# Moving more tile pairs to the VectorE transpose path: pair schedule, cast lead and per-trip transpose quota

A Trainium2 kernel in Tile, reviewed for correctness before it was run.

## The reference

~~~python
import numpy as np
def setup_inputs():
    batch, m, k, n = 16, 512, 1024, 768
    return {
        "x": np.random.randn(batch, m, k).astype(np.float32),
        "weight": np.random.randn(k, n).astype(np.float32),
        "sub_value": np.random.randn(batch, m, n).astype(np.float32),
    }
def reference(x: np.ndarray, weight: np.ndarray, sub_value: np.ndarray) -> np.ndarray:
    return (np.matmul(x, weight) - sub_value).astype(np.float32)
import numpy as _np_drawn
_drawn = setup_inputs
def setup_inputs():
    _np_drawn.random.seed(147538502)
    return _drawn()
~~~

## The kernel before

This version passed the check below.

~~~python
from contextlib import ExitStack
import concourse.bass as bass
import concourse.tile as tile
from concourse import bass_utils, mybir
from concourse._compat import with_exitstack
from concourse.masks import make_identity
P = 128
Q = 32
F32 = mybir.dt.float32
F16 = mybir.dt.float16
S = 8
G = 4
XA, SA, OA = 3, 2, 2
TA = 2
CA = 2
LEAD_DVE = 7
PER = 4
HEAD = 3
ON_DVE = frozenset(range(18, 60, 6))
HEAD_TRANSFERS = [('x', 0, 1), ('w', 0, 0), ('x', 1, 1), ('w', 1, 0), ('x', 2, 1), ('w', 2, 0), ('w', 3, 0), ('x', 3, 1), ('s', 0, 1), ('x', 4, 1), ('s', 1, 1), ('x', 5, 1), ('s', 2, 1), ('x', 6, 1), ('s', 3, 1), ('x', 7, 1), ('x', 8, 2), ('s', 4, 2), ('x', 10, 2), ('s', 6, 2)]
@with_exitstack
def kernel_body(
    ctx: ExitStack,
    tc: tile.TileContext,
    x: bass.AP,
    weight: bass.AP,
    sub_value: bass.AP,
    out: bass.AP,
):
    nc = tc.nc
    keep = tc.keep_in_program_order
    x_flat = x.flatten_outer_dims()
    sub_flat = sub_value.flatten_outer_dims()
    out_flat = out.flatten_outer_dims()
    M_TOT, K = x_flat.shape
    _, N = weight.shape
    n_mt = M_TOT // P
    n_g = n_mt // G
    NS = N // 2
    KW = K // 2
    n_c = KW // P
    x_s = x_flat.rearrange("(s p j) k -> s p j k", p=P, j=S)
    sub_s = sub_flat.rearrange("(s p j) n -> s p j n", p=P, j=S)
    out_s = out_flat.rearrange("(s p j) n -> s p j n", p=P, j=S)
    w_c = weight.rearrange("(c p r) n -> c p r n", p=P, r=2)
    def rows(view, mi, n):
        return view[mi // S][:, mi % S : mi % S + n]
    const_pool = ctx.enter_context(tc.tile_pool(name="const", bufs=1))
    w_pool = ctx.enter_context(tc.tile_pool(name="w_pool", bufs=1))
    x_pool = ctx.enter_context(tc.tile_pool(name="x_pool", bufs=4))
    x16_pool = ctx.enter_context(tc.tile_pool(name="x16_pool", bufs=CA + 2))
    xt_pool = ctx.enter_context(tc.tile_pool(name="xt_pool", bufs=TA + 3))
    x16p_pool = ctx.enter_context(tc.tile_pool(name="x16p_pool", bufs=2))
    xtp_pool = ctx.enter_context(tc.tile_pool(name="xtp_pool", bufs=2))
    so_pool = ctx.enter_context(tc.tile_pool(name="so_pool", bufs=7))
    psum_t_pool = ctx.enter_context(tc.tile_pool(name="psum_t", bufs=2, space=bass.MemoryType.PSUM))
    psum_o_pool = ctx.enter_context(tc.tile_pool(name="psum_o", bufs=3, space=bass.MemoryType.PSUM))
    ident = const_pool.tile([P, P], F32)
    make_identity(nc, ident)
    w_sb = w_pool.tile([P, n_c, 2, N], F16)
    x_t, so_t, x16_t, xt_t, ps_t, po_t = {}, {}, {}, {}, {}, {}
    def load_w(c):
        st = so_pool.tile([P, 2, N], F32, name="w_stage", tag="so_tile")
        keep(nc.sync.dma_start(out=st, in_=w_c[c]))
        for r in range(2):
            keep(nc.vector.tensor_copy(out=w_sb[:, c, r], in_=st[:, r]))
    def load_x(mi, n):
        g, j = divmod(mi, G)
        if j == 0:
            x_t[g] = x_pool.tile([P, G, K], F32, name="x_tile")
        keep(nc.sync.dma_start(out=x_t[g][:, j : j + n], in_=rows(x_s, mi, n)))
    def load_sub(mi, n):
        g, j = divmod(mi, G)
        if j == 0:
            so_t[g] = so_pool.tile([P, G, N], F32, name="so_tile")
        keep(nc.sync.dma_start(out=so_t[g][:, j : j + n], in_=rows(sub_s, mi, n)))
    def store(mi, n):
        g, j = divmod(mi, G)
        keep(nc.sync.dma_start(out=rows(out_s, mi, n), in_=so_t[g][:, j : j + n]))
    def cast(mi):
        g, j = divmod(mi, G)
        first = mi - mi % 2
        if first in ON_DVE:
            if mi == first:
                x16_t["pair", mi] = x16p_pool.tile([P, 2, K], F16, name="x16p_tile")
            keep(nc.scalar.copy(out=x16_t["pair", first][:, mi - first], in_=x_t[g][:, j]))
            return
        x16_t[mi] = x16_pool.tile([P, K], F16, name="x16_tile")
        keep(nc.scalar.copy(out=x16_t[mi], in_=x_t[g][:, j]))
    def transposes(mi):
        def one(c):
            def f():
                if c == 0:
                    ps_t[mi] = psum_t_pool.tile([P, K], F16, name="psum_t")
                keep(nc.tensor.transpose(
                    ps_t[mi].bitcast(F32)[:, c * P : (c + 1) * P],
                    x16_t[mi].bitcast(F32)[:, c * P : (c + 1) * P],
                    ident,
                ))
                if c == n_c - 1:
                    xt_t[mi] = xt_pool.tile([P, K], F16, name="xt_tile")
                    keep(nc.scalar.copy(out=xt_t[mi], in_=ps_t.pop(mi)))
                    x16_t.pop(mi)
            return f
        return [one(c) for c in range(n_c)]
    def transposes_dve(mi):
        x16 = x16_t.pop(("pair", mi)).bitcast(F32).rearrange("p j (c q) -> p (j c) q", c=n_c)
        xt_p = xtp_pool.tile([P, 2, K], F16, name="xtp_tile")
        xt_t[mi], xt_t[mi + 1] = xt_p[:, 0], xt_p[:, 1]
        xt = xt_p.bitcast(F32).rearrange("p j (c m) -> p (j c) m", c=n_c)
        def one(a, b):
            def f():
                keep(nc.vector.transpose(
                    xt[b * Q : (b + 1) * Q, :, a * Q : (a + 1) * Q],
                    x16[a * Q : (a + 1) * Q, :, b * Q : (b + 1) * Q],
                ))
            return f
        return [one(a, b) for a in range(P // Q) for b in range(P // Q)]
    def matmuls(mi, c):
        if c == 0:
            po_t[mi] = psum_o_pool.tile([P, 2, 512], F32, name="psum_o")
        for r in range(2):
            for h in range(2):
                keep(nc.tensor.matmul(
                    po_t[mi][:, h, :NS],
                    xt_t[mi][:, 2 * P * c + r : 2 * P * (c + 1) : 2],
                    w_sb[:, c, r, h * NS : (h + 1) * NS],
                    start=(c == 0 and r == 0),
                    stop=(c == n_c - 1 and r == 1),
                ))
    def finish(mi):
        g, j = divmod(mi, G)
        o = so_t[g][:, j].rearrange("p (h n) -> p h n", h=2)
        keep(nc.vector.tensor_tensor(
            out=o, in0=po_t.pop(mi)[:, :, :NS], in1=o, op=mybir.AluOpType.subtract
        ))
    for kind, at, n in HEAD_TRANSFERS:
        {"w": lambda: load_w(at), "x": lambda: load_x(at, n), "s": lambda: load_sub(at, n)}[kind]()
    idle_w = const_pool.tile([P, P], F16)
    idle_x = const_pool.tile([P, 512], F16)
    nc.vector.memset(idle_w, 0.0)
    nc.vector.memset(idle_x, 0.0)
    idle_o = psum_o_pool.tile([P, 2, 512], F32, name="psum_o")
    def idle(n):
        for _ in range(n):
            keep(nc.tensor.matmul(idle_o[:, 0], idle_w, idle_x, start=True, stop=True))
    def lead(mi):
        return LEAD_DVE if mi - mi % 2 in ON_DVE else TA + CA
    def transpose_tile(mi):
        for f in transposes(mi):
            f()
    idle(13)
    cast(0)
    transpose_tile(0)
    idle(5)
    matmuls(0, 0)
    cast(1)
    transpose_tile(1)
    idle(4)
    matmuls(0, 1)
    matmuls(1, 0)
    matmuls(1, 1)
    cast(2)
    transpose_tile(2)
    idle(3)
    matmuls(0, 2)
    matmuls(1, 2)
    for c in range(3):
        matmuls(2, c)
    cast(3)
    transpose_tile(3)
    for mi in range(HEAD):
        matmuls(mi, 3)
        finish(mi)
    for mi in range(HEAD + 1, HEAD + TA):
        cast(mi)
        transpose_tile(mi)
    for mi in range(HEAD + TA, n_mt):
        if mi - lead(mi) < HEAD:
            cast(mi)
    waiting = []
    for mi in range(HEAD, n_mt):
        g, j = divmod(mi, G)
        if j == 0 or mi == HEAD:
            if g + XA < n_g:
                load_x((g + XA) * G, G)
            if g + SA < n_g:
                load_sub((g + SA) * G, G)
            if g >= OA:
                store((g - OA) * G, G)
        t = mi + TA
        tr = transposes(t) if t < n_mt and t - t % 2 not in ON_DVE else []
        for c in range(n_c):
            matmuls(mi, c)
            if tr:
                tr[c]()
        for t in range(mi, n_mt):
            if t - lead(t) == mi:
                cast(t)
        finish(mi)
        if mi + LEAD_DVE - 1 in ON_DVE:
            waiting += transposes_dve(mi + LEAD_DVE - 1)
        for f in waiting[:PER]:
            f()
        del waiting[:PER]
    for g in range(n_g - OA, n_g - 1):
        store(g * G, G)
    store(n_mt - G, G - 2)
    store(n_mt - 2, 1)
    store(n_mt - 1, 1)
_INS = ['x', 'weight', 'sub_value']
_OUTS = [((16, 512, 768), 'float32')]
def kernel(**inputs):
    import numpy as _np
    import concourse.bacc as _bacc
    import concourse.tile as _tile
    from concourse import mybir as _mybir
    from concourse.bass_utils import run_bass_kernel_spmd as _run
    nc = _bacc.Bacc("TRN2", target_bir_lowering=False, num_devices=1)
    arrays, args = {}, []
    for name in _INS:
        a = _np.ascontiguousarray(inputs[name])
        if a.dtype.kind in "iu":
            a = a.astype(_np.int64)
        arrays[f"in_{name}_dram"] = a
        args.append(nc.dram_tensor(f"in_{name}_dram", a.shape, _mybir.dt.from_np(a.dtype), kind="ExternalInput").ap())
    for i, (shape, dtype) in enumerate(_OUTS):
        dt = _mybir.dt.from_np(_np.dtype(dtype))
        args.append(nc.dram_tensor(f"out_{i}_dram", shape, dt, kind="ExternalOutput").ap())
    with _tile.TileContext(nc) as tc:
        kernel_body(tc, *args)
    r = _run(nc, [arrays], core_ids=[0])
    got = tuple(r.results[0][f"out_{i}_dram"] for i in range(len(_OUTS)))
    return got[0]
~~~

## The change

The kernel computes `x @ weight - sub_value` over 64 row tiles. It transposes most x tiles on TensorE and some pairs on VectorE in 32×32 blocks. The change sends every second pair from tile 20 through tile 57 down the VectorE path, ten pairs instead of seven, to take work off TensorE and the PSUM evacuation. Casts for these pairs start eight tiles ahead instead of seven, and their block transposes are spread more thinly, three per trip, so that VectorE keeps up with the subtractions.

~~~diff
--- before.py
+++ after.py
@@ -12,12 +12,12 @@
 G = 4
 XA, SA, OA = 3, 2, 2
 TA = 2
 CA = 2
-LEAD_DVE = 7
-PER = 4
+LEAD_DVE = 8
+PER = 3
 HEAD = 3
-ON_DVE = frozenset(range(18, 60, 6))
+ON_DVE = frozenset(range(20, 60, 4))
 HEAD_TRANSFERS = [('x', 0, 1), ('w', 0, 0), ('x', 1, 1), ('w', 1, 0), ('x', 2, 1), ('w', 2, 0), ('w', 3, 0), ('x', 3, 1), ('s', 0, 1), ('x', 4, 1), ('s', 1, 1), ('x', 5, 1), ('s', 2, 1), ('x', 6, 1), ('s', 3, 1), ('x', 7, 1), ('x', 8, 2), ('s', 4, 2), ('x', 10, 2), ('s', 6, 2)]
 @with_exitstack
 def kernel_body(
     ctx: ExitStack,
~~~

## The check

The check is the build for the chip, then a run in the instruction-level simulator with its race detector on. The run must end, and the outputs must be finite and agree with the reference within bounds. The ways it can end:

A. it passes
B. a data race: two accesses to the same memory (SBUF, PSUM or DRAM) that nothing orders, a PSUM bank conflict among them
C. a semaphore race: a wait that different increments can meet, or an increment or clear that is not ordered with a wait and can change what the wait sees
D. deadlock or hang: instructions wait on each other for ever, whether the build finds the cycle, the simulator stops, or the run times out
E. NaN or inf turns up in an output or on the way
F. wrong values: finite, but they differ from the reference by more than the check allows
G. a read of memory that was never written or still holds another tile's data, or an access out of bounds
H. the build refuses the kernel: no space, an operand or instruction that the hardware rules do not allow, or a check of the builder such as low-precision accumulation
I. the chip stops the program with an error

## The review, before the run

**Transpose quota.** `transposes_dve` returns 16 closures per pair. The Trainium skill's "VectorE: DVE Perf Modes" page limits a VectorE transpose to 32×32 blocks, so all 16 are needed. `if mi + LEAD_DVE - 1 in ON_DVE` now fires at mi = 13, 17, 21, …, 49, once every 4 trips. `for f in waiting[:PER]` emits 3 per trip, which is 12 per 4 trips against 16 added. The old numbers were 16 per 6 trips with room for 24.

Trip 13+i emits ops 3i to 3i+2, and pair j (first tile 20+4j) owns ops 16j to 16j+15.
- Pair 20 ends at trip 18 and pair 24 at trip 23, both in time.
- Pair 28 owns ops 32–47, but trip 27 ends at op 44. `matmuls(28, c)` is therefore emitted before blocks a=3, b=1..3 are written, so it reads unwritten columns 96–127 in three partition quadrants.
- From pair 44 on, the first block write comes after the pair's first matmul: op 96 is in trip 45.
- Trips 13–63 emit 153 of 160 ops, so seven are never issued.

The data is wrong whatever else happens. The remaining question is what stops first.

**x16p slots (`bufs=2`).** Pair j's first cast is at trip 12+4j. It needs the slot of pair j-2, which is free only after that pair's last block transpose.
- Tile 36 needs op 47. Both are in trip 28, with the cast first in program order. ACT waits, but DVE can reach op 47.
- Tile 40 casts in trip 32 and needs op 63 in trip 34. `finish(34)` precedes op 63 on DVE and needs `xt_t[34]`. That copy is emitted in trip 32 before the cast, so this resolves.
- Tile 44 casts in trip 36 and needs op 79, the last of pair 36, emitted in trip 39.

The last case closes a cycle:
1. On DVE, op 79 follows `finish(39)`.
2. `finish(39)` needs `matmuls(39)`.
3. `matmuls(39)` needs `keep(nc.scalar.copy(out=xt_t[mi], in_=ps_t.pop(mi)))` for tile 39, emitted in trip 37.
4. On ACT that copy follows `cast(44)`.
5. `cast(44)` waits for the slot that op 79 frees.

Every one of these instructions is wrapped in `keep`, so neither engine may reorder around it. The old schedule finished each pair four trips after it was queued and never formed this loop. A slot cycle is found while building, before the simulator can meet the unwritten blocks of tile 28.

**Checked and safe**
- Cast against queue: `cast(20)` is in trip 12, `cast(21)` in trip 13, and `transposes_dve(20)` follows in trip 13.
- x data: group g is loaded at trip 4g-12 and first cast at 4g-8. Its last cast is at 4g-1, before group g+4 reuses the slot at 4g+4.
- PE and DVE tile sets are disjoint, and `t - t % 2 not in ON_DVE` matches `cast`.
- `psum_t` and `xt_pool`: fewer PE tiles use them, and the order is unchanged.
- `so_pool`, stores, the PSUM accumulation flags and the `[:, h, :NS]` bank split are untouched.
- Transpose shapes and dtypes are the ones that passed before. Numerics are unchanged.

**Least trusted place:** `PER = 3` against a pair every four tiles, felt through `x16p_pool` with two buffers. The main alternative is that reading `xtp_tile` before its blocks are written is reported first, because `keep` leaves the scheduler a way round the cycle.

A 1%, B 2%, C 1%, D 60%, E 3%, F 3%, G 26%, H 3%, I 1%.

Forecast: D

## The result

The version deadlocked.

~~~text
DeadlockException: Deadlock detected!
Tile x16p_tile_1227 (needed by I-1228, InstTensorCopy from kernel.py::86) is waiting for a slot of tag 'x16p_tile' (without tag= or offset=, a tile's tag is its name) of pool 'x16p_pool' (bufs=2); all of that tag's slots are held by x16p_tile_1005, x16p_tile_1116.
Tile x_tile_1420 (needed by I-1421, InstDMACopy from kernel.py::71) is waiting for a slot of tag 'x_tile' (without tag= or offset=, a tile's tag is its name) of pool 'x_pool' (bufs=4); all of that tag's slots are held by x_tile_1087, x_tile_1198, x_tile_1309, x_tile_976.
If the tiles on a line above must be live at the same time, raise bufs= for their tag or give some of them another tag.
  line 230, in kernel: with _tile.TileContext(nc) as tc:
~~~

## The repair

A later version passed the same check. Against the failing version:

~~~diff
--- before.py
+++ after.py
@@ -16,7 +16,7 @@
 LEAD_DVE = 8
 PER = 3
 HEAD = 3
-ON_DVE = frozenset(range(20, 60, 4))
+ON_DVE = frozenset(range(24,60,6))
 HEAD_TRANSFERS = [('x', 0, 1), ('w', 0, 0), ('x', 1, 1), ('w', 1, 0), ('x', 2, 1), ('w', 2, 0), ('w', 3, 0), ('x', 3, 1), ('s', 0, 1), ('x', 4, 1), ('s', 1, 1), ('x', 5, 1), ('s', 2, 1), ('x', 6, 1), ('s', 3, 1), ('x', 7, 1), ('x', 8, 2), ('s', 4, 2), ('x', 10, 2), ('s', 6, 2)]
 @with_exitstack
 def kernel_body(
~~~

## Why

The fault is the ratio between two changed lines. `ON_DVE = frozenset(range(20, 60, 4))` queues 16 block transposes every four trips. `PER = 3` lets `for f in waiting[:PER]` issue only 12 in that time, so the backlog grows by four per pair.

Number the pairs from j = 0 (first tile 20+4j). Pair j is queued at trip 13+4j and owns ops 16j to 16j+15. Op k is issued in trip 13 + ⌊k/3⌋. An x16p slot is released only after its pair's last op, and `x16p_pool` has `bufs=2`, so pair j's first cast, in trip 12+4j, needs pair j-2's last op.

- Pair 40 (j=5), cast in trip 32, needs op 63, issued in trip 34. `finish(34)` stands before it on DVE and needs tile 34's `xt_t` copy. ACT has that copy in trip 32, before the cast, so this resolves.
- Pair 44 (j=6), cast in trip 36, needs op 79 of pair 36, issued in trip 39.

In code order, with pair 36 holding the slot since trip 28, the second case runs:
1. trip 36, ACT: `cast(44)`, the waiter;
2. trip 37, ACT: the `xt_t` copy of tile 39;
3. trip 39, PE: `matmuls(39)`, which reads that copy;
4. trip 39, DVE: `finish(39)`;
5. trip 39, DVE: op 79, which frees pair 36's slot.

The cast waits for step 5, and step 5 waits through steps 4, 3 and 2 for ACT, which stands at the cast. `keep` pins each engine's order, so the scheduler has no way round. The other slot belongs to pair 40, whose ops come later still.

The message fits. If one counter numbers tiles and instructions, a trip divisible by four issues 5 ids for loads and store, 17 for the matmuls and 7 for the TensorE transposes before its pair cast. That makes 29, the gap from x_tile_1198 to x16p_tile_1227. The spacing of 111 is four steady trips.

The `x_tile` line is a consequence. The oldest holder, x_tile_976, was made eight trips before the blocked cast. By the count it is group 10, tiles 40–43. Tiles 42 and 43 are cast in trips 38 and 39, behind the stuck cast on ACT. x_tile_1420, made in trip 44, needs that slot.

The repair changes one line, `ON_DVE = frozenset(range(24,60,6))`. A pair now arrives every six trips, with room for 18 ops against 16. The pair starting at f is queued at f-7 and finished in trip f-2, before `matmuls(f, 0)`. From the third pair on, the slot it takes at f-8 was freed in trip f-14.

This is a cure, because it removes the backlog itself. It also removes the reads of unwritten `xtp_tile` blocks from pair 28 on, and the seven ops never issued. The step of 6 does this work. `LEAD_DVE = 8` and `PER = 3` stay. The move of the start to 24 is not needed by this arithmetic, but start 20 with step 6 is not run.

More `bufs`, as the message suggests, would leave the backlog and the unwritten reads (not run). `PER = 4` with step 4 would just balance (not run).

The message does not settle the absolute trip, since the number of instructions before the loop is not fully shown. Trip 36 rests on the count above.

## On a chip

The build stops, so this version never reaches a chip. If the same waits were emitted they could never be met, and the Trainium skill's "Debugging Trainium Hangs" page names unsatisfiable waits as a usual cause of hangs. By the code, the matmuls would also read blocks that the late transposes have not yet written; that is not run.

## The review in hindsight

The review was right. The deciding step was to number the block transposes and turn each pair's last op into a trip, "emitted in trip 39", then to follow `finish(39)` back to the ACT copy behind `cast(44)`. Working tiles 36 and 40 first showed that a late release alone is not a cycle. It also ranked the unwritten `xtp_tile` reads second because the build would meet the slot cycle earlier, and the run agrees with that order.

One small flaw remains. "The old schedule finished each pair four trips after it was queued" is one too many: with `PER = 4` the 16 ops fill the queueing trip and the next three. The x data line under "Checked and safe" is right in code order; once the cast is stuck, `x_pool` runs out as well, which is the second line of the message.

## What to carry to other kernels

When work is queued and drained by a fixed quota per trip, compare arrivals with the quota over one full period; a shortfall grows with every period that the loop runs. Then convert the last drained item into a trip number and compare it with the trip that first reads its result and with the trip in which its buffer is next claimed. If the claim comes first, follow the pinned order on each engine to see whether the draining item depends on work behind the claim. A deadlock message may list a second pool that is only starved by the first, so find which wait stands earlier before adding buffers.
